# A change to a kernel

A Trainium2 kernel in raw Bass for eight cores. Each change is traced through the code before it is run; then its result is given, and at the end why.

## The inputs

From the reference program:

~~~python
D_MODEL = 1024
BATCH = 8
SEQ = 2048
DEPTH = 2
DEC_BATCH = 128
DEC_SEQ = 8
PAST_LEN = 16384
PAGE_SIZE = 128
N_EVEN = (DEPTH + 1) // 2
N_ODD = DEPTH // 2
D_POOL = D_MODEL // 2
POOL_WINDOWS = (2, 4, 8, 16)
N_POOL_GROUPS = len(POOL_WINDOWS)
POOL_GROUP_DIM = D_POOL // N_POOL_GROUPS
POOL_BUF = max(POOL_WINDOWS) - 1
D_DW = D_MODEL // 2
DW_WIDTH = 31
D_SC = D_MODEL
SC_WIDTH = 3
D_FF = 2816
PLE_DIM = 256
NORM_EPS = 1e-6
LN_EPS = 1e-5
kernel_name = "hybrid_pool_conformer_shortconv_decoder_step"
def setup_inputs(seed: int = 0) -> dict:
    key = jax.random.key(seed)
    ks = jax.random.split(key, 32)
    f32 = jnp.float32
    def nrm(k, shape, scale=1.0):
        return jax.random.normal(k, shape, f32) * scale
    def gain(k, shape):
        return 1.0 + 0.05 * jax.random.normal(k, shape, f32)
    return {
        "x_prompt": nrm(ks[0], (BATCH, SEQ, D_MODEL)),
        "x_sample": nrm(ks[1], (DEC_BATCH, DEC_SEQ, D_MODEL)),
        "state_pool": nrm(ks[2], (N_EVEN, DEC_BATCH, POOL_BUF, D_POOL)),
        "state_dwconv": nrm(ks[3], (N_EVEN, DEC_BATCH, DW_WIDTH - 1, D_DW)),
        "state_shortconv": nrm(ks[4], (N_ODD, DEC_BATCH, SC_WIDTH - 1, D_SC)),
        "p_prompt": nrm(ks[5], (DEPTH, BATCH, SEQ, PLE_DIM)),
        "p_sample": nrm(ks[6], (DEPTH, DEC_BATCH, DEC_SEQ, PLE_DIM)),
        "norm_ffn": gain(ks[7], (DEPTH, 2, D_MODEL)),
        "w_ffn_gate_up": nrm(ks[8], (DEPTH, 2, D_MODEL, 2 * D_FF), D_MODEL ** -0.5),
        "w_ffn_down": nrm(ks[9], (DEPTH, 2, D_FF, D_MODEL), D_FF ** -0.5),
        "norm_mix": gain(ks[10], (DEPTH, D_MODEL)),
        "w_in_even": nrm(ks[11], (N_EVEN, D_MODEL, D_POOL + 2 * D_DW), D_MODEL ** -0.5),
        "pool_proj": nrm(ks[12], (N_EVEN, N_POOL_GROUPS, POOL_GROUP_DIM, POOL_GROUP_DIM), POOL_GROUP_DIM ** -0.5),
        "pool_scale": gain(ks[13], (N_EVEN, D_POOL)),
        "dw_weight": nrm(ks[14], (N_EVEN, DW_WIDTH, D_DW), DW_WIDTH ** -0.5),
        "dw_bias": nrm(ks[15], (N_EVEN, D_DW), 0.02),
        "dw_ln_gain": gain(ks[16], (N_EVEN, D_DW)),
        "dw_ln_bias": nrm(ks[17], (N_EVEN, D_DW), 0.02),
        "w_out_even": nrm(ks[18], (N_EVEN, D_POOL + D_DW, D_MODEL), (D_POOL + D_DW) ** -0.5),
        "w_in_odd": nrm(ks[19], (N_ODD, D_MODEL, 3 * D_SC), D_MODEL ** -0.5),
        "sc_weight": nrm(ks[20], (N_ODD, SC_WIDTH, D_SC), SC_WIDTH ** -0.5),
        "w_out_odd": nrm(ks[21], (N_ODD, D_SC, D_MODEL), D_SC ** -0.5),
        "norm_ple": gain(ks[22], (DEPTH, D_MODEL)),
        "w_ple_gate": nrm(ks[23], (DEPTH, D_MODEL, D_MODEL), D_MODEL ** -0.5),
        "w_ple_proj": nrm(ks[24], (DEPTH, PLE_DIM, D_MODEL), PLE_DIM ** -0.5),
        "norm_ple_proj": gain(ks[25], (DEPTH, D_MODEL)),
        "norm_final": gain(ks[26], (D_MODEL,)),
    }
~~~

## The kernel

This version passes the check below. Parts that the changes do not touch are left out, as marked.

~~~python
import numpy as np
import contextlib
import concourse.bass as bass
import concourse.mybir as mybir
from concourse.bass_utils import run_bass_kernel_spmd
F32 = mybir.dt.float32
BF16 = mybir.dt.bfloat16
AF = mybir.ActivationFunctionType
ALU = mybir.AluOpType
NCORES = 8
D = 1024
DFF = 2816
SEQ = 2048
NS = 16
TS = 8
PLE = 256
TCOLS = SEQ + NS * TS
BLOCKS = [(0, 512), (512, 512), (1024, 512), (1536, 512), (2048, 128)]
NB = len(BLOCKS)
SB = NB - 1
NORM_EPS = 1e-6
LN_EPS = 1e-5
HPARTS = [list(range(0, 8)), list(range(8, 15)), list(range(15, 22))]
RINGC = 16384
NWSEM = 16
CG = 32
NSTEP = SEQ // 8
ROWC = NSTEP + NS
UCC = 4 + NSTEP + NS
CWN = 8
PCOL = {}
_pc = 0
def _padd(name, n):
    global _pc
    PCOL[name] = _pc
    _pc += n
# ... lines 37 to 45 left out
_padd("dw_bias", CG)
_padd("ln_gain", CG)
_padd("ln_bias", CG)
NPAR = _pc
EVEN_ORDER = [(0, 3), (1, 2), (2, 1), (3, 0)]
def weight_tile_list():
    tiles = []
    for l in range(2):
        def ffn(f):
            for pi, part in enumerate(HPARTS):
                for m in part:
                    tiles.append((("gu", l, f, m), 2048))
                if f == 1 and pi == 0:
                    tiles.append((("wpt", l), 2048))
                if f == 1 and pi == 2:
                    tiles.append((("plep", l), 2048))
                for mo in range(8):
                    tiles.append((("dn", l, f, pi, mo), len(part) * 128))
# ... lines 64 to 81 left out
def _kc(w):
    k, n = w.shape
    return w.reshape(k // 128, 128, n).transpose(1, 0, 2)
# ... lines 85 to 135 left out
def pack_params(inp):
    p = np.zeros((128, NPAR), np.float32)
    def put(name, vec):
        v = np.asarray(vec, np.float32).reshape(-1, 128).T
        p[:, PCOL[name]:PCOL[name] + v.shape[1]] = v
    def put_cg(name, vec):
        v = np.asarray(vec, np.float32).reshape(CG, 16).T
        p[:, PCOL[name]:PCOL[name] + CG] = np.repeat(v, 8, axis=0)
# ... lines 144 to 150 left out
    put_cg("dw_bias", inp["dw_bias"][0])
    put_cg("ln_gain", inp["dw_ln_gain"][0])
    put_cg("ln_bias", inp["dw_ln_bias"][0])
    sc = inp["sc_weight"][0]
    p[:, PCOL["sc_w"]:PCOL["sc_w"] + 24] = sc.T.reshape(8, 128, 3).transpose(1, 0, 2).reshape(128, 24)
    return p
def pack_conv(inp):
    dw = np.asarray(inp["dw_weight"][0], np.float32)
    out = np.zeros((16, 8, CG, 5, 8), np.float32)
    for q in range(8):
        for d in range(5):
            for p in range(8):
                k = 8 * d + q - p - 2
                if 0 <= k <= 30:
                    out[:, q, :, d, p] = dw[k].reshape(CG, 16).T
    return np.ascontiguousarray(out.reshape(128, CG, 40))
def _fm(a):
    t, f = a.shape
    return a.T.reshape(f // 128, 128, t).transpose(1, 0, 2)
def pack_core(inp, i):
# ... lines 171 to 178 left out
    def st(a):
        s, r, c = a.shape
        return np.ascontiguousarray(a.transpose(2, 1, 0).reshape(c // 128, 128, r * s).transpose(1, 0, 2))
    sd = inp["state_dwconv"][0, i * NS:(i + 1) * NS]
    sp = np.zeros((NS, 32, 512), np.float32)
    sp[:, 2:] = sd
    stc = sp.reshape(NS, 4, 8, CG, 16).transpose(4, 2, 3, 1, 0).reshape(128, CG, 4 * NS)
    return {
        "xT": np.ascontiguousarray(xT, dtype=np.float32),
        "pT": np.ascontiguousarray(pT.reshape(128, 4, TCOLS), dtype=np.float32),
        "st_pool": st(inp["state_pool"][0, i * NS:(i + 1) * NS]),
        "st_dw": st(sd),
# ... lines 191 to 193 left out
ENGS = ("pe", "act", "dve", "pool", "sp")
EPOCH = 30000
class Sched:
    def __init__(self):
        self.q = {e: [] for e in ENGS}
        self.cnt = {e: 0 for e in ENGS}
        self.segs = {}
        self.waited = {e: {} for e in ENGS}
        self.dma_cnt = {}
        self.arena = {}
        self.sem_names = set()
        self.label = ""
        self.pe_labels = []
        self.clock = {}
        self.tclock = {}
    def reg(self, handle, arena, base):
        self.arena[handle.name] = (arena, base, mybir.dt.size(handle.dtype))
    def region(self, ap):
        name = ap.tensor.name
        if name not in self.arena:
            return None
        arena, base, es = self.arena[name]
        pat = list(ap.ap)
        pstride = pat[0][0]
        off = ap.offset % pstride if pstride > 0 else ap.offset
        ext = 1
        for s, c in pat[1:]:
            ext += (c - 1) * s
        return arena, base + off * es, base + (off + ext) * es
# ... lines 223 to 236 left out
                new.append([slo, lo, w, list(rs)])
            if shi > hi:
                new.append([hi, shi, w, list(rs)])
            olo, ohi = max(slo, lo), min(shi, hi)
            if not is_write:
                new.append([olo, ohi, w, rs + [ticket]])
                covered.append((olo, ohi))
        if is_write:
            new.append([lo, hi, ticket, []])
        else:
            covered.sort()
            cur = lo
            for olo, ohi in covered:
                if olo > cur:
                    new.append([cur, olo, None, [ticket]])
                cur = max(cur, ohi)
            if cur < hi:
                new.append([cur, hi, None, [ticket]])
        self.segs[arena] = new
    def op(self, eng, fn, reads=(), writes=(), dma_sem=None, extra_deps=(), dma_total=None):
        if dma_sem is not None:
            n = self.dma_cnt.get(dma_sem, 0) + 1
            self.dma_cnt[dma_sem] = n
            ticket = (dma_sem, 0, 16 * (dma_total if dma_total is not None else n))
            self.sem_names.add(dma_sem)
        else:
            self.cnt[eng] += 1
            ep, v = divmod(self.cnt[eng] - 1, EPOCH)
            ticket = (f"{eng}_{ep}", ep, v + 1)
            self.sem_names.add(ticket[0])
        deps = set(extra_deps)
        for ap in reads:
            r = self.region(ap)
            if r is not None:
                self._access(r[0], r[1], r[2], ticket, False, deps)
        for ap in writes:
            r = self.region(ap)
            if r is not None:
                self._access(r[0], r[1], r[2], ticket, True, deps)
        deps.discard(ticket)
        best = {}
        for (s, ep, v) in deps:
            key = s.rsplit("_", 1)[0] if s.split("_")[0] in ENGS else s
            if key not in best or (ep, v) > best[key][1:]:
                best[key] = (s, ep, v)
        waits = []
        clk = self.clock.setdefault(eng, {})
        for key, (s, ep, v) in best.items():
            if eng == "pe" and key == "pe":
                continue
            if key != eng and clk.get(key, (-1, -1)) >= (ep, v):
                continue
            prev = self.waited[eng].get(key)
            if prev is not None and prev >= (ep, v):
                continue
            self.waited[eng][key] = (ep, v)
            waits.append((s, v))
            for k2, val in self.tclock.get((s, ep, v), {}).items():
                if k2 != eng and clk.get(k2, (-1, -1)) < val:
                    clk[k2] = val
            if key != eng and clk.get(key, (-1, -1)) < (ep, v):
                clk[key] = (ep, v)
        snap = dict(clk)
        own_key = ticket[0].rsplit("_", 1)[0] if ticket[0].split("_")[0] in ENGS else ticket[0]
        snap[own_key] = (ticket[1], ticket[2])
        self.tclock[ticket] = snap
        self.q[eng].append((waits, fn, ticket))
        return ticket
def build_program():
    nc = bass.Bass("TRN2", target_bir_lowering=False)
    S = Sched()
    wtiles = weight_tile_list()
    WTOT = sum(n for k, n in wtiles if k[0] != "cw")
    d_xT = nc.dram_tensor("xT", [128, 8, TCOLS], F32, kind="ExternalInput").ap()
    d_pT = nc.dram_tensor("pT", [128, 4, TCOLS], F32, kind="ExternalInput").ap()
    d_stp = nc.dram_tensor("st_pool", [128, 4, 15 * NS], F32, kind="ExternalInput").ap()
    d_stdw = nc.dram_tensor("st_dw", [128, 4, 30 * NS], F32, kind="ExternalInput").ap()
    d_stdc = nc.dram_tensor("st_dwc", [128, CG, 4 * NS], F32, kind="ExternalInput").ap()
    d_stsc = nc.dram_tensor("st_sc", [128, 8, 2 * NS], F32, kind="ExternalInput").ap()
    d_par = nc.dram_tensor("params", [128, NPAR], F32, kind="ExternalInput").ap()
    d_cvw = nc.dram_tensor("convw", [128, CG, 40], F32, kind="ExternalInput").ap()
    d_msk = nc.dram_tensor("masksin", [128, 256], F32, kind="ExternalInput").ap()
    d_gpr = nc.dram_tensor("gpprow", [128, 2, D], F32, kind="ExternalInput").ap()
    d_w = nc.dram_tensor("wts", [128, WTOT], F32, kind="ExternalInput").ap()
    d_u = nc.dram_tensor("u_pm", [512, 8, ROWC], BF16).ap()
    d_yb = nc.dram_tensor("yb_pm", [512, 8, ROWC], BF16).ap()
    d_yT = nc.dram_tensor("yT", [128, 8, TCOLS], F32, kind="ExternalOutput").ap()
    d_o_pp = nc.dram_tensor("o_pool_p", [128, 4, 15], F32, kind="ExternalOutput").ap()
    d_o_ps = nc.dram_tensor("o_pool_s", [128, 4, 15 * NS], F32, kind="ExternalOutput").ap()
    d_o_dp = nc.dram_tensor("o_dw_p", [128, 4, 30], F32, kind="ExternalOutput").ap()
    d_o_ds = nc.dram_tensor("o_dw_s", [128, 4, 30 * NS], F32, kind="ExternalOutput").ap()
    d_o_sp = nc.dram_tensor("o_sc_p", [128, 8, 2], F32, kind="ExternalOutput").ap()
    d_o_ss = nc.dram_tensor("o_sc_s", [128, 8, 2 * NS], F32, kind="ExternalOutput").ap()
    cur = [(nc.sbuf_base + 63) // 64 * 64]
    top = nc.sbuf_top
    def alloc(name, shape, dt, at=None):
        nbytes = int(np.prod(shape[1:])) * mybir.dt.size(dt)
        if at is None:
            off = cur[0]
            cur[0] += (nbytes + 63) // 64 * 64
            assert cur[0] <= top, (name, cur[0], top)
        else:
            off = at
        h = nc.alloc_sbuf_tensor_at(name, list(shape), dt, offset=off)
        S.reg(h, "sb", off)
        return h
    X = alloc("x", [128, 8, TCOLS], F32)
    h_off = cur[0]
    H = alloc("h", [128, 8, TCOLS], BF16)
    V = alloc("v", [128, CG, ROWC], F32, at=h_off)
    z0 = cur[0]
    cur[0] += 8 * TCOLS * 2 + 2 * TCOLS * 2
    HID = alloc("hid", [128, 8, TCOLS], BF16, at=z0)
    z1 = z0 + 4 * TCOLS * 2
    z2 = z0 + 8 * TCOLS * 2
    z3 = z2 + TCOLS * 2
    PT = alloc("pt", [128, 2, TCOLS], BF16, at=z2)
    YCAT = alloc("ycat", [128, 8, TCOLS], BF16, at=z0)
    STP = alloc("stp", [128, 3, 15 * NS], F32, at=z0)
    UFX = []
    for i_, o_ in enumerate((z3, z3 + 1024, z0 + 3 * 15 * NS * 4)):
        UFX.append((alloc(f"uf{i_}", [128, 128], F32, at=o_), alloc(f"xo{i_}", [128, 128], F32, at=o_ + 512)))
    HLD = [alloc(f"hld{i_}", [128, 512], F32, at=z0 + 6 * TCOLS * 2 + i_ * 2048) for i_ in range(4)]
    UC = alloc("uc", [128, CG, UCC], BF16, at=z1)
    ucs_off = z1 + CG * UCC * 2
    UCS = alloc("ucs", [128, CG, 4 * NS], BF16, at=ucs_off)
    assert ucs_off + CG * 4 * NS * 2 <= z3
    STSC = alloc("stsc", [128, 8, 2 * NS], F32, at=z2)
    YS = [alloc(f"ys{j}", [128, 8, ROWC], BF16, at=h_off + j * 8 * ROWC * 4) for j in range(4)]
    YST = [alloc("yst0", [128, 8, ROWC], BF16, at=z2), alloc("yst1", [128, 8, ROWC], BF16, at=z3)]
    VBQ = alloc("vbq", [128, 4, 2, ROWC], BF16, at=z3)
    US = [alloc("us0", [128, 8, ROWC], BF16, at=z1 + 3 * 8 * UCC * 2),
          alloc("us1", [128, 8, ROWC], BF16, at=z1 + 2 * 8 * UCC * 2),
          alloc("us2", [128, 8, ROWC], BF16, at=z3),
          alloc("us3", [128, 8, ROWC], BF16, at=z1 + 3 * 8 * UCC * 2)]
    RING = alloc("ring", [128, RINGC], BF16)
    PAR = alloc("par", [128, NPAR], F32)
    CVW = alloc("cvw", [128, CG, 40], BF16)
    ONES = alloc("ones", [128, 128], BF16)
    MASKS = alloc("masks", [128, 256], BF16)
    CMASK, QMASK = MASKS[:, 0:128], MASKS[:, 128:256]
    WPG = alloc("wpg", [128, 2, 256], BF16)
    RC = alloc("rc", [128, 16], F32)
    PTAIL = alloc("ptail", [128, 4, 16], F32)
    ZTAIL = alloc("ztail", [128, 8, 2], F32)
    STP0 = alloc("stp0", [128, 15 * NS], F32)
    O_DP = alloc("o_dp", [128, 4, 30], F32)
    NPB = 3
    PB = [alloc(f"pb{i}", [128, 512], BF16) for i in range(NPB)]
    SCW = 528
    NRS = [alloc(f"nrs{i}", [128, 512], F32) for i in range(2)]
    NSCR = (top - cur[0]) // (SCW * 4 + (-SCW * 4) % 64)
    scr_off = [cur[0] + i * ((SCW * 4 + 63) // 64 * 64) for i in range(NSCR)]
    SCR = [alloc(f"scr{i}", [128, SCW], F32) for i in range(NSCR)]
    SCRB = [alloc(f"scrb{i}", [128, 2 * SCW], BF16, at=scr_off[i]) for i in range(NSCR)]
    assert NSCR >= 8, NSCR
    nrs_i = [0]
    scr_i = [0]
    pb_i = [0]
    def scratch(bf=False):
        i = scr_i[0] % NSCR
        scr_i[0] += 1
        return SCRB[i] if bf else SCR[i]
    PS = []
    for i in range(8):
        p = nc.alloc_psum_tensor(f"ps{i}", [128, 512], F32)
        S.arena[p.name] = ("ps", i * 2048, 4)
        PS.append(p)
    ps_i = [0]
    banks = [list(PS)]
    def bank():
        p = banks[0][ps_i[0] % len(banks[0])]
        ps_i[0] += 1
        return p
    def pcol(name, c=0, n=1):
        return PAR[:, PCOL[name] + c:PCOL[name] + c + n]
    def act(out, in_, func, bias=None, scale=None):
        kw = {}
        rd = [in_]
        if bias is not None:
            kw["bias"] = bias
            if not isinstance(bias, float):
                rd.append(bias)
        if scale is not None:
            kw["scale"] = scale
            if not isinstance(scale, float):
                rd.append(scale)
        S.op("act", lambda e: e.activation(out=out, in_=in_, func=func, **kw), reads=rd, writes=[out])
    def inv_sqrt(out, in_, eps, scale):
        t = scratch()
        n = in_.shape[1]
        act(t[:, 0:n], in_, AF.Ln, bias=eps, scale=scale)
        act(out, t[:, 0:n], AF.Exp, scale=-0.5)
    def tt(eng, out, in0, in1, op):
        S.op(eng, lambda e: e.tensor_tensor(out=out, in0=in0, in1=in1, op=op), reads=[in0, in1], writes=[out])
    def dve_tt(out, in0, in1, op):
        tt("dve", out, in0, in1, op)
    def dve_stt(out, in0, scalar, in1, op0, op1):
        rd = [in0, in1] + ([] if isinstance(scalar, float) else [scalar])
        S.op("dve", lambda e: e.scalar_tensor_tensor(out=out, in0=in0, scalar=scalar, in1=in1, op0=op0, op1=op1),
             reads=rd, writes=[out])
    def dve_ts(out, in0, s1, op0):
        rd = [in0] + ([] if isinstance(s1, float) else [s1])
        S.op("dve", lambda e: e.tensor_scalar(out=out, in0=in0, scalar1=s1, scalar2=None, op0=op0),
             reads=rd, writes=[out])
    def dve_copy(out, in_):
        S.op("dve", lambda e: e.tensor_copy(out=out, in_=in_), reads=[in_], writes=[out])
    def dve_memset(out, val):
        S.op("dve", lambda e: e.memset(out, val), writes=[out])
    PE_FW = [None]
    pet = [0.0]
    def mm_multi(items, rd, wr):
        def fn(e):
            ins = None
            for i, (ps_ap, l, r, st, sp) in enumerate(items):
                ins = e.matmul(ps_ap, l, r, start=st, stop=sp)
                if i == 0 and PE_FW[0] is not None:
                    ins._wait_ge(*PE_FW[0])
                    PE_FW[0] = None
            return ins
        for (ps_ap, _, _, _, _) in items:
            pet[0] += max(56, int(np.prod(ps_ap.shape[1:])) / 2.4 + 3) / 1000.0
        S.pe_labels.extend([S.label] * len(items))
        S.op("pe", fn, reads=rd, writes=wr)
    def mm_group(ps_ap, pairs, start=True, stop=True):
        n = len(pairs)
        mm_multi([(ps_ap, l, r, start and i == 0, stop and i == n - 1) for i, (l, r) in enumerate(pairs)],
                 [a for pr in pairs for a in pr], [ps_ap])
    def mm_split(ps_ap, pairs):
        for i, pr in enumerate(pairs):
            mm_group(ps_ap, [pr], start=(i == 0), stop=(i == len(pairs) - 1))
    def dma(eng, out, in_, sem, total=None, extra=()):
        return S.op(eng, lambda e: e.dma_start(out=out, in_=in_), reads=[in_], writes=[out], dma_sem=sem,
                    dma_total=total, extra_deps=extra)
    def dma_group(eng, pairs, sem, extra=()):
        tot = S.dma_cnt.get(sem, 0) + len(pairs)
        tk = None
        for (out, in_) in pairs:
            tk = dma(eng, out, in_, sem, total=tot, extra=extra)
        return tk
    wt_off = {}
    o = 0
    for key, n in wtiles:
        wt_off[key] = (o, n)
        if key[0] != "cw":
            o += n
    class WStream:
        def __init__(self):
            self.pos = 0
            self.head = 0
            self.live = {}
            self.nd = 0
            self.last = {}
            self.tk = {}
            self.gate = ()
        def place(self, n):
            for a in [self.head, 0] + sorted(hi for _, hi in self.live.values()):
                if a + n <= RINGC and not any(a < hi and lo < a + n for lo, hi in self.live.values()):
                    return a
            return None
        def fill(self, upto=10 ** 6):
            while self.pos < min(upto, len(wtiles)):
# ... lines 499 to 508 left out
                self.nd += 1
                extra = list(self.gate)
                if s in self.last:
                    extra.append(self.last[s])
                off = wt_off[key][0]
                self.last[s] = dma("pool", RING[:, a:a + n], d_w[:, off:off + n], f"wsem{s}", extra=extra)
                self.tk[key] = self.last[s]
        def get(self, key):
            if key not in self.live:
                self.fill()
            assert key in self.live, ("no room for", key, self.live)
            a, b = self.live[key]
            return RING[:, a:b]
        def done(self, key):
            self.live.pop(key)
            self.fill()
    W = WStream()
    pend = []
    def _run(st):
        lab = S.label
        st[2]()
        S.label = lab
    stage = [0]
    def ensure(b):
        while any(st[0] <= (stage[0] - 1, b) for st in pend):
            _run(pend.pop(0))
    def tick(k=2, upto=NB):
        for _ in range(k):
            if not pend or pend[0][1] > pet[0] or pend[0][0] > (stage[0], upto):
                return
            _run(pend.pop(0))
    def push_norm(b, gname, SQ, delay=2.0, split=False, own=False):
# ... lines 541 to 543 left out
        def stats():
            S.label = "norm_" + gname
            pb = bank()
            (mm_split if split else mm_group)(pb[:, 0:n], [(ONES[:, :], SQ[:, c, c0:c0 + n]) for c in range(8)])
            rs = NRS[nrs_i[0] % 2]
            nrs_i[0] += 1
            inv_sqrt(rs[:, 0:n], pb[:, 0:n], NORM_EPS, 1.0 / D)
            box.append(rs)
        tag = (stage[0] - own, b)
        pend.append([tag, pet[0] + delay, stats])
        def mk(c):
            def scale():
                dst = X if final else H
                dve_stt(dst[:, c, c0:c0 + n], X[:, c, c0:c0 + n], pcol(gname, c), box[0][:, 0:n], ALU.mult, ALU.mult)
                if final:
                    dma("sp", d_yT[:, c, c0:c0 + n], X[:, c, c0:c0 + n], "ysem")
            return scale
        for c in range(8):
            pend.append([tag, 0.0, mk(c)])
    def square(SQ, c, b):
        c0, n = BLOCKS[b]
        act(SQ[:, c, c0:c0 + n], X[:, c, c0:c0 + n], AF.Square)
    def lead_order(nt, lead):
        return [(t, b) for b in range(NB) for t in range(lead)] + [(t, b) for t in range(lead, nt) for b in range(NB)]
    def load_x(b, gate=(), sems=None):
        c0, n = BLOCKS[b]
        pairs = [(X[:, c, c0:c0 + n], d_xT[:, c, c0:c0 + n]) for c in range(8)]
        if sems is None:
            return dma_group("sp", pairs, f"xsem{b}", extra=gate)
        return [dma("sp", o_, i_, f"{sems}_{c}", extra=gate) for c, (o_, i_) in enumerate(pairs)]
    dma("sp", PAR[:, :], d_par[:, :], "psem")
    x0_tk = load_x(0, sems="x0")
    dve_memset(ONES[:, :], 1.0)
# ... lines 577 to 583 left out
    W.fill(2)
    x1_tk = load_x(1, gate=(W.tk[("gu", 0, 0, 0)],), sems="x1")
    W.gate = (x1_tk[5],)
    W.fill(3)
    W.gate = ()
    W.fill()
    load_x(2, gate=(W.tk[("gu", 0, 0, 6)],))
    load_x(3)
    load_x(4)
    def squares_two(b):
        c0, n = BLOCKS[b]
        for c in range(8):
            if c % 2 == 0:
                square(H, c, b)
            else:
                dve_tt(H[:, c, c0:c0 + n], X[:, c, c0:c0 + n], X[:, c, c0:c0 + n], ALU.mult)
# ... lines 600 to 605 left out
    def late_loads():
        dma("sp", STP[:, :, :], d_stp[:, 1:4, :], "stsem1")
        dma("sp", STP0[:, :], d_stp[:, 0, :], "stsem2")
        dma("pool", UCS[:, :, :], d_stdc[:, :, :], "stsem3")
        dma("pool", CVW[:, :, :], d_cvw[:, :, :], "cvsem")
        dma("pool", MASKS[:, :], d_msk[:, :], "msksem")
        dma("sp", d_o_ps[:, :, 0:7 * NS], d_stp[:, :, 8 * NS:15 * NS], "osem_a")
        dma("sp", d_o_ds[:, :, 0:22 * NS], d_stdw[:, :, 8 * NS:30 * NS], "osem_b")
    def emb_hook(l, mo):
        lab = S.label
        S.label = f"embst{l}"
        if mo == 0:
            wt = W.get(("wpt", l)).rearrange("p (k n) -> p k n", k=8)
            for a in range(2):
                pb = bank()
                mm_group(pb[:, 0:256], [(wt[:, k, a * 128:(a + 1) * 128], wt[:, k, :]) for k in range(8)])
                act(WPG[:, a, :], pb[:, 0:256], AF.Copy)
            W.done(("wpt", l))
        if 2 <= mo <= 6:
# ... lines 625 to 641 left out
        S.label = lab
    emb_pr = []
    def load_pt(l):
        dma_group("pool", [(PT[:, a, :], d_pT[:, l * 2 + a, :]) for a in range(2)], f"ptsem{l}")
    def ffn(l, f, next_g, first=False):
        stage[0] += 1
        for pi, part in enumerate(HPARTS):
            nt = len(part)
            S.label = f"gu{l}{f}"
# ... lines 651 to 656 left out
            else:
                order = [(t, b) for t in range(nt) for b in range(NB)]
            last = {t: i for i, (t, b) in enumerate(order)}
            for oi, (t, b) in enumerate(order):
                ensure(b)
                wt = W.get(("gu", l, f, part[t])).rearrange("p (k n) -> p k n", k=8)
                c0, n = BLOCKS[b]
                pg, pu = bank(), bank()
# ... lines 665 to 667 left out
                sg = scratch()
                act(sg[:, 0:n], pg[:, 0:n], AF.Silu)
                dve_tt(HID[:, t, c0:c0 + n], pu[:, 0:n], sg[:, 0:n], ALU.mult)
                if first and pi == 0:
                    if oi == 1:
                        squares_two(1)
                    for b_ in {1: (1,), 12: (2,), 16: (3, 4)}.get(oi, ()):
                        push_norm(b_, next_first, H, delay=0.0, split=(b_ == 1), own=True)
                tick(4)
# ... lines 677 to 679 left out
            def dn_item(mo, b):
                c0, n = BLOCKS[b]
                wt = W.get(("dn", l, f, pi, mo))
                pb = bank()
                mm_group(pb[:, 0:n], [(wt[:, i * 128:(i + 1) * 128], HID[:, i, c0:c0 + n]) for i in range(nt)])
                dve_stt(X[:, mo, c0:c0 + n], pb[:, 0:n], 0.5, X[:, mo, c0:c0 + n], ALU.mult, ALU.add)
# ... lines 686 to 692 left out
            else:
                if f == 1:
                    wp = W.get(("plep", l)).rearrange("p (k n) -> p k n", k=2)
                    for hh in range(2):
                        gr = scratch()
                        dma("sp", gr[:, 0:512], d_gpr[:, l, hh * 512:(hh + 1) * 512], f"gpr{l}{hh}")
                        for k in range(2):
                            dve_stt(wp[:, k, hh * 512:(hh + 1) * 512], wp[:, k, hh * 512:(hh + 1) * 512], 0.5,
# ... lines 701 to 709 left out
    def even_mixer(next_g):
        stage[0] += 1
        nt = len(EVEN_ORDER)
        order = lead_order(nt, 2)
        last = {t: i for i, (t, b) in enumerate(order)}
        ppq = []
        dvt = [0.0]
        built = [0]
        def cw_ap(cg):
            cw = W.get(("cw",))
            i = cg % CWN
            return cw[:, i * 640:(i + 1) * 640].rearrange("p (d c) -> p d c", d=5)
        def build_cw(eng):
            cg = built[0]
            built[0] += 1
            out = cw_ap(cg).rearrange("p d (c q) -> p d c q", q=8)
            w = CVW[:, cg, :].rearrange("p (d q) -> p d q", d=5).unsqueeze(2).to_broadcast([128, 5, 16, 8])
            m = CMASK.rearrange("p (c q) -> p c q", q=8).unsqueeze(1).to_broadcast([128, 5, 16, 8])
            tt(eng, out, w, m, ALU.mult)
        def pad(j):
            a = UC[:, 8 * j:8 * j + 8, 0:4]
            S.op("pool", lambda e: e.memset(a, 0.0), writes=[a])
        def vg_item(j, b):
            c0, n = BLOCKS[b]
            wt = W.get(("vgxa", j)).rearrange("p (k n) -> p k n", k=8)
            pv, pg = bank(), bank()
            mm_group(pv[:, 0:n], [(wt[:, k, 0:128], H[:, k, c0:c0 + n]) for k in range(8)])
            mm_group(pg[:, 0:n], [(wt[:, k, 128:256], H[:, k, c0:c0 + n]) for k in range(8)])
            th, vh = scratch(), scratch()
            act(th[:, 0:n], pg[:, 0:n], AF.Tanh, scale=0.5)
            act(vh[:, 0:n], pv[:, 0:n], AF.Copy, scale=0.5)
            if b == SB:
                dst = US[j][:, :, NSTEP:ROWC]
                i0 = th[:, 0:n].rearrange("p (q s) -> p q s", q=8)
                i1 = vh[:, 0:n].rearrange("p (q s) -> p q s", q=8)
                uf = UFX[j][0] if j < 3 else scratch()
                dve_stt(uf[:, 0:n], th[:, 0:n], 1.0, vh[:, 0:n], ALU.add, ALU.mult)
                dma("sp", d_o_ds[:, j, 22 * NS:30 * NS], uf[:, 0:n], f"od{j}")
            else:
                s0 = c0 // 8
                dst = US[j][:, :, s0:s0 + 64]
                i0 = th[:, 0:n].rearrange("p (s q) -> p q s", q=8)
                i1 = vh[:, 0:n].rearrange("p (s q) -> p q s", q=8)
            dve_stt(dst, i0, 1.0, i1, ALU.add, ALU.mult)
            if b == SB - 1:
                dve_stt(O_DP[:, j, :], th[:, n - 30:n], 1.0, vh[:, n - 30:n], ALU.add, ALU.mult)
            dvt[0] = max(dvt[0], pet[0]) + 0.8
        def pool_item(c, b):
            c0, n = BLOCKS[b]
            is_s = b == SB
            wt = W.get(("vgxa", 3 - c)).rearrange("p (k n) -> p k n", k=8)
            pb = bank()
            mm_group(pb[:, 0:n], [(wt[:, k, 256:384], H[:, k, c0:c0 + n]) for k in range(8)])
            st = NS if is_s else 1
            P = 15 * st
            w = 2 << c
            xe = scratch()
            if is_s:
                dve_copy(xe[:, 0:P], STP[:, c - 1, :] if c else STP0[:, :])
            else:
                dve_copy(xe[:, 0:P], PTAIL[:, c, 0:15])
            act(xe[:, P:P + n], pb[:, 0:n], AF.Copy)
            if is_s:
                if c:
                    xo = UFX[3 - c][1]
                    act(xo[:, 0:n], pb[:, 0:n], AF.Copy)
                    dma("sp", d_o_ps[:, c, 7 * NS:15 * NS], xo[:, 0:n], f"op{c}")
                else:
                    dma("sp", d_o_ps[:, c, 7 * NS:15 * NS], xe[:, P:P + n], f"op{c}")
            else:
                dve_copy(PTAIL[:, c, 0:15], xe[:, n:n + 15])
            L = P + n
            src = xe
            step = 1
            while step < w:
                dst = scratch()
                lo = (2 * step - 1) * st
                dve_tt(dst[:, lo:L], src[:, lo:L], src[:, lo - step * st:L - step * st], ALU.add)
                src = dst
                step *= 2
            po = PB[pb_i[0] % NPB]
            pb_i[0] += 1
            dve_stt(po[:, 0:n], src[:, P:L], 1.0 / w, xe[:, P:L], ALU.mult, ALU.subtract)
            if b == 0:
                tmp = scratch()
                dve_tt(tmp[:, 0:w - 1], src[:, P:P + w - 1], RC[:, 0:w - 1], ALU.mult)
                dve_tt(po[:, 0:w - 1], tmp[:, 0:w - 1], xe[:, P:P + w - 1], ALU.subtract)
            dvt[0] = max(dvt[0], pet[0] + 0.8) + (n / 512.0) * (0.65 * (c + 1) + 0.9) + 0.5
            ppq.append((dvt[0] + 0.7, c, b, po))
        def pp_run(force=False):
            while ppq and (force or ppq[0][0] <= pet[0] or len(ppq) >= NPB):
                _, c, b, po = ppq.pop(0)
                c0, n = BLOCKS[b]
                lab = S.label
                S.label = "even_pp"
                wpp = W.get(("pp",))
                pq = bank()
                mm_group(pq[:, 0:n], [(wpp[:, c * 128:(c + 1) * 128], po[:, 0:n])])
                act(HID[:, c, c0:c0 + n], pq[:, 0:n], AF.Copy, scale=pcol("pool_scale", c))
                S.label = lab
        ucv = d_u.rearrange("(g c) q s -> (c q) g s", c=16)
        for oi, (t, b) in enumerate(order):
            ensure(b)
            j, c = EVEN_ORDER[t]
            S.label = "even_vg"
            vg_item(j, b)
            tick(3)
            pp_run()
            S.label = "even_xa"
            pool_item(c, b)
            tick(3)
            pp_run()
            if oi >= 6 and built[0] < CWN:
                build_cw("dve")
            if last[t] == oi:
                W.done(("vgxa", j))
                tk = dma("sp", d_u[j * 128:(j + 1) * 128, :, :], US[j][:, :, :], f"us{j}")
                g0 = 8 * j
                if j < 2:
                    pad(j)
                dma("sp", UC[:, g0:g0 + 8, 4:4 + ROWC], ucv[:, g0:g0 + 8, :], f"uc{j}", extra=(tk,))
        dma("sp", d_o_dp[:, :, :], O_DP[:, :, :], "odp")
        dma("sp", d_o_pp[:, :, :], PTAIL[:, :, 0:15], "opp")
        S.label = "even_conv"
        banks[0] = PS[0:6]
        p1, p2 = PS[6], PS[7]
        while built[0] < CWN:
            build_cw("dve")
        def conv(cg):
            w = cw_ap(cg)
            pb = bank()
            S.label = "even_conv"
            items = [(pb[:, 0:ROWC], w[:, 4, :], UC[:, cg, 4:4 + ROWC], True, False)]
            for d in range(4):
                items.append((pb[:, 0:NSTEP], w[:, d, :], UC[:, cg, d:d + NSTEP], False, False))
                items.append((pb[:, NSTEP:ROWC], w[:, d, :], UCS[:, cg, NS * d:NS * d + NS], False, d == 3))
            mm_multi(items, [w[:, :, :], UC[:, cg, :], UCS[:, cg, :]], [pb[:, 0:ROWC]])
            act(V[:, cg, :], pb[:, 0:ROWC], AF.Identity, bias=pcol("dw_bias", cg))
            S.op("pool", lambda e, o=VBQ[:, cg % 4, 0, :], i=V[:, cg, :]: e.tensor_copy(out=o, in_=i),
                 reads=[V[:, cg, :]], writes=[VBQ[:, cg % 4, 0, :]])
            if cg % 2 == 0:
                act(VBQ[:, cg % 4, 1, :], pb[:, 0:ROWC], AF.Square, bias=pcol("dw_bias", cg))
            else:
                dve_tt(VBQ[:, cg % 4, 1, :], V[:, cg, :], V[:, cg, :], ALU.mult)
        def stat(cg):
            S.label = "even_lnst"
            for i, p in enumerate((p1, p2)):
                mm_group(p[:, 0:ROWC], [(QMASK, VBQ[:, cg % 4, i, :])], start=(cg == 0), stop=(cg == CG - 1))
        LAG = 3
        for cg in range(CG):
            conv(cg)
            if cg == 8:
                pad(2)
                pad(3)
            if cg + CWN < CG:
                build_cw("dve")
            if cg >= LAG:
                stat(cg - LAG)
            if cg >= 4:
                pp_run()
        for cg in range(CG - LAG, CG):
            stat(cg)
        pp_run(True)
        W.done(("cw",))
        W.done(("pp",))
        S.label = "even_ln"
        mu, rs, msq, var = NRS[0], NRS[1], scratch(), scratch()
        n = ROWC
        dve_ts(mu[:, 0:n], p1[:, 0:n], 1.0 / 512, ALU.mult)
        dve_tt(msq[:, 0:n], mu[:, 0:n], mu[:, 0:n], ALU.mult)
        dve_stt(var[:, 0:n], p2[:, 0:n], 1.0 / 512, msq[:, 0:n], ALU.mult, ALU.subtract)
        dve_stt(var[:, 0:n], var[:, 0:n], 0.0, var[:, 0:n], ALU.max, ALU.max)
        inv_sqrt(rs[:, 0:n], var[:, 0:n], LN_EPS, 1.0)
        mub = mu[:, 0:n].unsqueeze(1).to_broadcast([128, 8, n])
        rsb = rs[:, 0:n].unsqueeze(1).to_broadcast([128, 8, n])
        banks[0] = list(PS)
        ysv = d_yb.rearrange("(g c) q s -> (c q) g s", c=16)
        def vj(j):
            return V[:, 8 * j:8 * j + 8, :]
        def ln_sub(j, eng):
            if eng == "pool":
                for g in range(8 * j, 8 * j + 8, 2):
                    tt(eng, V[:, g:g + 2, :], V[:, g:g + 2, :], mub[:, 0:2, :], ALU.subtract)
            else:
                tt(eng, vj(j), vj(j), mub, ALU.subtract)
        def ln_mul(j):
            dve_tt(vj(j), vj(j), rsb, ALU.mult)
            for g in range(8 * j, 8 * j + 8):
                act(YST[j % 2][:, g - 8 * j, :], V[:, g, :], AF.Silu, bias=pcol("ln_bias", g), scale=pcol("ln_gain", g))
            tk = dma("sp", ysv[:, 8 * j:8 * j + 8, :], YST[j % 2][:, :, :], f"yst{j}")
            dma("sp", YS[j][:, :, :], d_yb[j * 128:(j + 1) * 128, :, :], f"ys{j}", extra=(tk,))
        def to_time(j, eng):
            for b, (c0, n_) in enumerate(BLOCKS):
                dst = HID[:, 4 + j, c0:c0 + n_]
                if b == SB:
                    src = YS[j][:, :, NSTEP:ROWC]
                    dst = dst.rearrange("p (q s) -> p q s", q=8)
                else:
                    src = YS[j][:, :, c0 // 8:c0 // 8 + 64].rearrange("p q s -> p s q")
                    dst = dst.rearrange("p (s q) -> p s q", q=8)
                if eng == "act":
                    act(dst, src, AF.Copy)
                else:
                    S.op(eng, lambda e, o=dst, i=src: e.tensor_copy(out=o, in_=i), reads=[src], writes=[dst])
        S.label = "even_out"
        def out_item(mo, b, ks, hold=None):
            c0, n_ = BLOCKS[b]
            pb = bank()
            mm_group(pb[:, 0:n_], [(W.get(("oute", k))[:, mo * 128:(mo + 1) * 128], HID[:, k, c0:c0 + n_])
                                   for k in ks])
            xs = X[:, mo, c0:c0 + n_]
            if hold is not None:
                t = HLD[len(hold)] if len(hold) < 4 else scratch()
                act(t[:, 0:n_], pb[:, 0:n_], AF.Copy)
                hold.append((xs, t[:, 0:n_]))
            else:
                dve_tt(xs, pb[:, 0:n_], xs, ALU.add)
        held = []
        def drop(k):
            for _ in range(k):
                xs, t = held.pop(0)
                tt("pool", xs, xs, t, ALU.add)
        pre = [(mo, NB - 2) for mo in range(8)] + [(mo, b) for b in range(NB - 2) for mo in range(8)]
        for mo, b in pre[:12]:
            out_item(mo, b, range(4), hold=held)
        for j in range(4):
            ln_sub(j, "dve")
            ln_mul(j)
        to_time(0, "pool")
        drop(4)
        to_time(1, "pool")
        drop(8)
        for mo, b in pre[12:]:
            out_item(mo, b, range(4))
        to_time(2, "act")
        to_time(3, "act")
        for b in range(NB):
            for mo in range(8):
                out_item(mo, b, range(4, 8) if b < NB - 1 else range(8))
                square(H, mo, b)
                tick(2, 1)
            push_norm(b, next_g, H, delay=5.0)
        for k in range(8):
            W.done(("oute", k))
    def odd_mixer(next_g):
        stage[0] += 1
        S.label = "odd_in"
        order = lead_order(8, 2)
        last = {t: i for i, (t, b) in enumerate(order)}
        for oi, (c, b) in enumerate(order):
            ensure(b)
            wt = W.get(("ino", c)).rearrange("p (k n) -> p k n", k=8)
            c0, n = BLOCKS[b]
            is_s = b == SB
            st = NS if is_s else 1
            P = 2 * st
            pgb, pgc, pxv = bank(), bank(), bank()
            mm_group(pgc[:, 0:n], [(wt[:, k, 128:256], H[:, k, c0:c0 + n]) for k in range(8)])
            mm_group(pxv[:, 0:n], [(wt[:, k, 256:384], H[:, k, c0:c0 + n]) for k in range(8)])
            mm_group(pgb[:, 0:n], [(wt[:, k, 0:128], H[:, k, c0:c0 + n]) for k in range(8)])
            gcs, ze, a1 = scratch(), scratch(), scratch()
            act(gcs[:, 0:n], pgc[:, 0:n], AF.Copy)
            if is_s:
                dve_copy(ze[:, 0:P], STSC[:, c, :])
            else:
                dve_copy(ze[:, 0:P], ZTAIL[:, c, :])
            dve_tt(ze[:, P:P + n], pxv[:, 0:n], gcs[:, 0:n], ALU.mult)
            if is_s:
                dma("sp", d_o_ss[:, c, :], ze[:, P + 6 * NS:P + 8 * NS], f"oss{c}")
            else:
                dve_copy(ZTAIL[:, c, :], ze[:, n:n + 2])
            act(a1[:, 0:n], ze[:, 0:n], AF.Copy, scale=pcol("sc_w", c * 3 + 0))
            dve_stt(a1[:, 0:n], ze[:, st:st + n], pcol("sc_w", c * 3 + 1), a1[:, 0:n], ALU.mult, ALU.add)
            dve_stt(a1[:, 0:n], ze[:, 2 * st:2 * st + n], pcol("sc_w", c * 3 + 2), a1[:, 0:n], ALU.mult, ALU.add)
            dve_tt(YCAT[:, c, c0:c0 + n], pgb[:, 0:n], a1[:, 0:n], ALU.mult)
            tick(5)
            if last[c] == oi:
                W.done(("ino", c))
        dma("sp", d_o_sp[:, :, :], ZTAIL[:, :, :], "osp")
        S.label = "odd_out"
        for b in range(NB):
            c0, n = BLOCKS[b]
            for mo in range(8):
                wt = W.get(("outo", mo)).rearrange("p (k n) -> p k n", k=8)
                pb = bank()
                mm_group(pb[:, 0:n], [(wt[:, k, :], YCAT[:, k, c0:c0 + n]) for k in range(8)])
                dve_tt(X[:, mo, c0:c0 + n], pb[:, 0:n], X[:, mo, c0:c0 + n], ALU.add)
                square(H, mo, b)
                tick(2, 1)
                if b == NB - 1:
                    W.done(("outo", mo))
            push_norm(b, next_g, H)
    def ple(l, next_g):
        stage[0] += 1
        S.label = f"ple{l}"
        wp = W.get(("plep", l)).rearrange("p (k n) -> p k n", k=2)
        sqq = []
        for b in range(NB):
            c0, n = BLOCKS[b]
            ensure(b)
            for mo in range(8):
                wt = W.get(("pleg", l, mo)).rearrange("p (k n) -> p k n", k=8)
                pe_, pz = bank(), bank()
                mm_group(pe_[:, 0:n], [(wp[:, k, mo * 128:(mo + 1) * 128], PT[:, k, c0:c0 + n]) for k in range(2)])
                mm_group(pz[:, 0:n], [(wt[:, k, :], H[:, k, c0:c0 + n]) for k in range(8)])
                th, t1 = scratch(), scratch()
                act(th[:, 0:n], pz[:, 0:n], AF.Tanh, scale=0.5)
                dve_stt(t1[:, 0:n], th[:, 0:n], 1.0, pe_[:, 0:n], ALU.add, ALU.mult)
                tt("pool", X[:, mo, c0:c0 + n], X[:, mo, c0:c0 + n], t1[:, 0:n], ALU.add)
                sqq.append((mo, b))
                if len(sqq) > 3:
# ... lines 1021 to 1032 left out
    for l in range(2):
# ... lines 1034 to 1042 left out
        if l == 0:
            dma("sp", STSC[:, :, :], d_stsc[:, :, :], "stsem4")
    stage[0] += 1
    ensure(NB)
# ... lines 1047 to 1049 left out
    with contextlib.ExitStack() as stack:
        for sname in sem_list:
            sem_objs[sname] = stack.enter_context(nc.semaphore(sname))
        block = stack.enter_context(nc.Block())
        def run_engine(e, name):
            for waits, fn, ticket in S.q[name]:
                fused = None
                if name == "pe" and waits:
                    PE_FW[0] = (sem_objs[waits[-1][0]], waits[-1][1])
                    waits = waits[:-1]
                if name in ("act", "dve") and waits:
                    fused = waits[-1]
                    waits = waits[:-1]
# ... lines 1063 to 1069 left out
                else:
                    ins.then_inc(sem_objs[ticket[0]], 16)
            if name == "sp":
                for sn in out_sems:
                    e.wait_ge(sem_objs[sn], 16 * S.dma_cnt[sn])
        block.tensor(lambda e: run_engine(e, "pe"))
        block.scalar(lambda e: run_engine(e, "act"))
        block.vector(lambda e: run_engine(e, "dve"))
        block.gpsimd(lambda e: run_engine(e, "pool"))
        block.sync(lambda e: run_engine(e, "sp"))
    nc._pe_labels = S.pe_labels
    return nc
_CACHE = {}
def kernel(**inputs):
# ... lines 1084 to 1104 left out
    R = res.results
    def unfm(a):
        return a.transpose(2, 1, 0).reshape(a.shape[2], -1)
# ... lines 1108 to 1115 left out
    for i in range(NCORES):
        yT = np.asarray(R[i]["yT"])
        y_prompt[i] = unfm(yT[:, :, 0:SEQ])
        ys = unfm(yT[:, :, SEQ:TCOLS]).reshape(TS, NS, D).transpose(1, 0, 2)
        y_sample[i * NS:(i + 1) * NS] = ys
        def st_s(a, rows):
            return unfm(np.asarray(a)).reshape(rows, NS, -1).transpose(1, 0, 2)
# ... lines 1123 to 1130 left out
~~~

## The check

Each version is built for the chip and then run in the instruction-level simulator with its race detector on. The run must end, and the outputs must be finite and agree with the reference within bounds. A version can fail by a data race, a semaphore race, a deadlock, NaN or inf, wrong values, a read of memory that it has not written, or a refusal by the build. The simulator fills memory that was never written with NaN and refuses most reads of bytes that still belong to an earlier tile.

## Change 1, to the kernel above

~~~diff
--- before.py
+++ after.py
@@ -354,7 +354,7 @@
     YCAT = alloc("ycat", [128, 8, TCOLS], BF16, at=z0)
     STP = alloc("stp", [128, 3, 15 * NS], F32, at=z0)
     UFX = []
-    for i_, o_ in enumerate((z3, z3 + 1024, z0 + 3 * 15 * NS * 4)):
+    for i_, o_ in enumerate((z3, z0 + 2 * 15 * NS * 4, z0 + 2 * 15 * NS * 4 + 1024)):
         UFX.append((alloc(f"uf{i_}", [128, 128], F32, at=o_), alloc(f"xo{i_}", [128, 128], F32, at=o_ + 512)))
     HLD = [alloc(f"hld{i_}", [128, 512], F32, at=z0 + 6 * TCOLS * 2 + i_ * 2048) for i_ in range(4)]
     UC = alloc("uc", [128, CG, UCC], BF16, at=z1)
@@ -362,8 +362,10 @@
     UCS = alloc("ucs", [128, CG, 4 * NS], BF16, at=ucs_off)
     assert ucs_off + CG * 4 * NS * 2 <= z3
     STSC = alloc("stsc", [128, 8, 2 * NS], F32, at=z2)
-    YS = [alloc(f"ys{j}", [128, 8, ROWC], BF16, at=h_off + j * 8 * ROWC * 4) for j in range(4)]
-    YST = [alloc("yst0", [128, 8, ROWC], BF16, at=z2), alloc("yst1", [128, 8, ROWC], BF16, at=z3)]
+    YS = [alloc(f"ys{j}", [128, 8, ROWC], BF16, at=z3 if j == 0 else h_off + (j - 1) * 8 * ROWC * 4)
+          for j in range(4)]
+    YST = [alloc(f"yst{j}", [128, 8, ROWC], BF16, at=a_)
+           for j, a_ in enumerate((z1, z1 + TCOLS * 2, z2, h_off + 4 * ROWC * 4))]
     VBQ = alloc("vbq", [128, 4, 2, ROWC], BF16, at=z3)
     US = [alloc("us0", [128, 8, ROWC], BF16, at=z1 + 3 * 8 * UCC * 2),
           alloc("us1", [128, 8, ROWC], BF16, at=z1 + 2 * 8 * UCC * 2),
@@ -858,9 +860,8 @@
         LAG = 3
         for cg in range(CG):
             conv(cg)
-            if cg == 8:
-                pad(2)
-                pad(3)
+            if cg in (12, 20):
+                pad(2 if cg == 12 else 3)
             if cg + CWN < CG:
                 build_cw("dve")
             if cg >= LAG:
@@ -894,10 +895,11 @@
                 tt(eng, vj(j), vj(j), mub, ALU.subtract)
         def ln_mul(j):
             dve_tt(vj(j), vj(j), rsb, ALU.mult)
-            for g in range(8 * j, 8 * j + 8):
-                act(YST[j % 2][:, g - 8 * j, :], V[:, g, :], AF.Silu, bias=pcol("ln_bias", g), scale=pcol("ln_gain", g))
-            tk = dma("sp", ysv[:, 8 * j:8 * j + 8, :], YST[j % 2][:, :, :], f"yst{j}")
-            dma("sp", YS[j][:, :, :], d_yb[j * 128:(j + 1) * 128, :, :], f"ys{j}", extra=(tk,))
+            for g in range(8):
+                act(YST[j][:, g, :], V[:, 8 * j + g, :], AF.Silu, bias=pcol("ln_bias", 8 * j + g),
+                    scale=pcol("ln_gain", 8 * j + g))
+                src = YST[j][:, g, :]
+                dma("sp", YS[j][16 * g:16 * g + 16, :, :], src, f"ys{j}", total=S.dma_cnt.get(f"ys{j}", 0) // 8 * 8 + 8)
         def to_time(j, eng):
             for b, (c0, n_) in enumerate(BLOCKS):
                 dst = HID[:, 4 + j, c0:c0 + n_]
~~~

### Trace

1. The hunks.
- UFX: pair 0 stays at `z3`. Pair 1 moves to z0+1920 and pair 2 to z0+2944.
- YS/YST: YS0 goes to `z3`, and YS1..3 go one V block lower than before. YST becomes four tiles, at z1, z1+4352, z2 and h_off+4352.
- Pads: `pad(2)` runs after conv(12) and `pad(3)` after conv(20).
- `ln_mul`: the DRAM bounce through `d_yb` goes. Each g now has one SBUF-to-SBUF DMA, eight per j, on semaphore `ys{j}`. Semaphores `yst{j}` go.

2. Map in bytes from z0. TCOLS*2 = 4352, so z1 = 17408, z2 = 34816, z3 = 39168 and the end is 43520. STP is 3*240*4 = 2880 bytes, at 0..2880. UC is 32*276*2 = 17664, at 17408..35072. UCS is 35072..39168. HLD is 26112..34304. From h_off, V block j is 8704j..8704j+8704, and the H/V area holds 34816. All placements use `at=`, so no total grows.

3. UFX pair 1 is 1920..2944 and lies over STP row 2 (1920..2880). Can `uf1` destroy a row still needed? Row 2 is `STP[:, c - 1, :]` with c=3, which is t=0. `lead_order(4, 2)` gives (0,0),(1,0),...,(0,4),(1,4),(2,0).... At (0,4), `pool_item(3, 4)` copies row 2. The first write of uf1 is `vg_item(1, 4)` at (1,4), later. `_access` is partly left out, but its printed tail records readers and writers by byte range, and the write takes its deps in `_access`. Row 1 (960..1920), read at (1,4) by c=2, ends exactly where uf1 begins. Row 0 is read at (2,4). No live row is hit.

4. UFX pair 2 is 2944..3968, past STP. Who else writes there? `pp_run` writes HID[:,0] at 0..4352 for c=0, which is t=3. uf2 and xo2 are written at (2,4), and their DMAs read them under tickets od2 and op1. The c=0 HID write then has those tickets as readers and waits. Pairs 1 and 2 abut at 2944 without overlap. UFX0 at z3 is read by od0/op3 before US2 (t=2) writes z3, under the same tracking.

5. Pads. Is UC[:, 16:24, 0:4] zero before conv(16)? `pad(2)` is emitted after conv(12), and conv(13) to conv(15) read only cg 13..15. conv(16) reads UC[:,16,:], whose last writer is the pad, so PE waits on pool. `pad(3)` follows conv(20) and precedes conv(24). The pad region spans seven rows plus four elements, so it also takes the UC load as predecessor, and PE's wait on the pad covers that load.

6. Can the pad placement deadlock? The pool queue holds the copy for cg 12 before pad(2). That copy needs VBQ slot 0 free, hence stat(8), emitted on PE during cg=11. Pad(2) waits for DMA uc2, issued before the conv phase. For pad(3), copy 20 needs stat(16), emitted at cg=19, and uc3 is equally early. All edges point backwards in emission order, so there is no cycle.

7. YST0 at 17408..21760 lies over UC cg 0..7, and YST1 at 21760..26112 over cg 7..15. Both are first written in `ln_mul`, after all convs, and the writes take PE readers as deps. Does YST1 touch HLD, which is live then? HLD0 starts at 26112, exactly at YST1's end. YST2 at 34816..39168 starts above HLD's end at 34304. UC's tail and UCS there are already consumed.

8. YS0 at z3 lies over VBQ (4352 bytes). The last VBQ readers are stat(31) matmuls, and the first ys0 DMA takes them as deps, directly or through a clock already reached. YS1 is h_off+0..4352, over V cg 0..3. YST3 is 4352..8704, over V cg 4..7. YS2 is 8704..13056 in V block 1, and YS3 is 17408..21760 in V block 2. At j=1 the DMA overwrites block 0, whose Silu readers were emitted at j=0. At j=2 it overwrites block 1, and at j=3 block 2. YST3 is written at j=3. So no DMA overwrites a block that a later g of the same j still reads, which matters because the DMA for g=0 now issues before Silu g=1..7.

9. Semaphore totals: `total=S.dma_cnt.get(f"ys{j}", 0) // 8 * 8 + 8`. First DMA: count 0 gives 8. Fourth: count 3 gives 8. Eighth: count 7 gives 8. All carry ticket (ys_j, 0, 128), and the real increments sum to 8*16 = 128. The Trainium skill's DMA page warns that intermediate values of a shared semaphore prove nothing; here every reader waits for the full 128, which all eight must supply.

10. Do the eight DMAs wait on each other? `region` ignores partitions, so g=1 sees YS[j] last written by its own ticket, and `deps.discard(ticket)` removes it. Real writes go to partitions 0..15, 16..31, ..., 112..127, so they are disjoint. The predecessors of the destination are waited for only by g=0, but SP executes its waits in order before issuing g=1..7, so those issue later still. Each DMA's source YST[j][:, g, :] is its own 544 bytes per partition and brings a wait for its own Silu ticket.

11. Does `tclock` overwriting lose an order? Each of the eight DMAs stores its snapshot under one key, and the last remains. A wait for 128 includes the eighth DMA, issued after all SP waits, so the snapshot is true of whoever waits. No op between g=0 and g=7 depends on ys_j: Silu g+1 writes another slice, and the V row it reads is not under YS[j] (step 8).

12. Values. Source partition is 8c+q for c in 0..15. Element order of `YST[j][:, g, :]` is (8c+q, s), 128*272 = 34816 elements. Destination `YS[j][16 * g:16 * g + 16, :, :]` runs (c, q, s), 16*8*272 = 34816. The orders match. Formerly row j*128+16g+c of `d_yb` took partition 8c+q from group 8j+g and came back to partition 16g+c. The mapping is identical. Bias and scale columns 8j+g are the old g.

13. Legality of that DMA. Both sides are BF16, there is no cast, and partitions are walked only by dim 0 on each side. The skill's warning about later dims stepping partitions is not met: the destination's later dims stay in its row. Shapes [16,8,272] and [128,272] differ in rank. The Trainium skill does not say whether a builder demands equal shapes; it describes choosing engines from both sides' own slowest dims (128 and 16, so k=16), which admits unequal shapes. This stays the open risk.

14. Consumers. `to_time(0, "pool")` reads YS0 and writes HID[:,4] at 17408..21760, exactly YST0. The write has the ys0 readers as deps, at 128. `to_time(1)` writes HID[:,5] = YST1 likewise. HID[:,6] and HID[:,7] cover HLD, whose first four entries pool consumes in `drop(4)`; act waits on pool. `square(H, ...)` overwrites YS1..3 and YST3 later, after the `to_time` reads, with tracked deps. `d_yb` and `ysv` remain unused, which harms no data.

15. Leftovers. `out_sems` is formed in left-out lines; for any ys{j} in it, 16*8 = 128 is reached.

16. Weighing. No race, stale byte, cycle or wrong index was found. The riskiest new access is the per-group DMA into `YS[j][16 * g:16 * g + 16, :, :]`, closed by the common total of 8 and the equal (c, q, s) order. The remaining doubt is a builder refusal over the unequal shapes. The forecast is that the version should pass.

Verdict before the run: it passes the check (chance of passing: 77 in 100).

### Result

The version passed the check.

## Why change 1 passed

A near version deadlocked:

~~~text
DeadlockException: Deadlock detected!
simulate(): machine quiescent with 17 timeline(s) still parked — deadlock:
  core 0 I-15086: parked on SemWait { wait: SyncWait { sync_type: semaphore, id: 181, ant_name: Some("ys0"), wait_mode: sem_ge_imm, wait_value: Some(128), wait_reg: None }, receive_overhead_ns: 8 }
  core 0 I-17250: parked on SemWait { wait: SyncWait { sync_type: semaphore, id: 130, ant_name: Some("pool_0"), wait_mode: sem_ge_imm, wait_value: Some(79), wait_reg: None }, receive_overhead_ns: 11 }
[cut]
~~~

From that version to this one:

~~~diff
--- before.py
+++ after.py
@@ -363,7 +363,8 @@
     assert ucs_off + CG * 4 * NS * 2 <= z3
     STSC = alloc("stsc", [128, 8, 2 * NS], F32, at=z2)
-    YS = [alloc(f"ys{j}", [128, 8, ROWC], BF16, at=h_off + j * 8 * ROWC * 4) for j in range(4)]
+    YS = [alloc(f"ys{j}", [128, 8, ROWC], BF16, at=z3 if j == 0 else h_off + (j - 1) * 8 * ROWC * 4)
+          for j in range(4)]
     YST = [alloc(f"yst{j}", [128, 8, ROWC], BF16, at=a_)
-           for j, a_ in enumerate((z1, z1 + TCOLS * 2, z2, z3))]
+           for j, a_ in enumerate((z1, z1 + TCOLS * 2, z2, h_off + 4 * ROWC * 4))]
     VBQ = alloc("vbq", [128, 4, 2, ROWC], BF16, at=z3)
     US = [alloc("us0", [128, 8, ROWC], BF16, at=z1 + 3 * 8 * UCC * 2),
~~~

The change could most easily have broken in `ln_mul`. DMA g=0 is now emitted before Silu g=1, and all eight DMAs of a j share one ticket of 8*16 = 128. Any Silu that depends on `ys{j}` inside that loop waits for DMAs queued behind itself.

In the near version YS0 began at `h_off`, covering bytes 0..4352 of V, the rows cg 0..3 at 1088 bytes each. After DMA g=0, `_access` records ys0/128 as the writer of those bytes. Silu g=1 reads V[:, 1, :] at 1088..2176, so ACT waits for 128. DMA g=1 needs that Silu's result in `YST[j][:, g, :]`. Only DMA g=0 can complete, giving 16 of 128. The message shows I-15086 parked on "ys0" at 128, likely that Silu. The `pool_0` wait for 79 is likely downstream.

The line `at=z3 if j == 0 else h_off + (j - 1) * 8 * ROWC * 4` prevents this. YS0 lies over VBQ, and YS1, YS2 and YS3 lie in V blocks 0, 1 and 2, whose Silus came in an earlier j. YST3 at h_off+4352 covers V rows 4..7, also finished.

The passing kernel had the old YS placement, but its single read-back DMA followed all eight Silus. The rule comes from the code's ticket totals and from the message.

The trace in hindsight. The forecast was right. Step 8 decided it, with step 9's total of 128: "no DMA overwrites a block that a later g of the same j still reads". Step 11 adds that no op between g=0 and g=7 depends on ys_j. Together these exclude the near version's deadlock, though the trace did not spell out that cycle.



The result settles step 13's doubt for this build: the [16,8,272] destination with the [128,272] source is accepted, and the checked values agree. Steps 3, 4, 8 and 10 lean on `_access`, which is partly left out. Step 15 leans on the left-out `out_sems`. A chip run is not run.

To carry over. When one DMA is split into several that share a completion total and are interleaved with their producers, check that their destination does not overlap anything a later producer in the same group reads or writes. Such an overlap makes that producer wait for the full total.
